# A change to a kernel

A Trainium2 kernel in Tile. Each change is traced through the code before it is run; then its result is given, and at the end why.

## The inputs

From the reference program:

~~~python
D_MODEL = 1024
BATCH = 1
SEQ = 512
DEPTH = 2
HEAD_DIM = 64
ROT_DIM = HEAD_DIM // 4
ROPE_THETA = 500000.0
A_HEADS = (D_MODEL // 2) // (2 * HEAD_DIM)
B_HEADS = (D_MODEL // 2) // HEAD_DIM
KV_LORA = D_MODEL // 4
IDX_HEADS = 4
IDX_DIM = 64
TOPK_MAX = 256
QBLOCK = 128
C_WIDTH = D_MODEL // 2
CONV_W = 3
POOL_WINDOWS = (2, 4, 8, 16)
POOL_WIDTH = D_MODEL // 2
POOL_GROUP = POOL_WIDTH // len(POOL_WINDOWS)
MEM_LEN = 256
X_HEADS = 4
X_HEAD_DIM = D_MODEL // 8
D_FF = 4 * D_MODEL
EPS = 1e-6
N_EVEN = (DEPTH + 1) // 2
N_ODD = DEPTH // 2
EVEN_SPLITS = (A_HEADS * 2 * HEAD_DIM, A_HEADS * 2 * HEAD_DIM, A_HEADS * 2 * HEAD_DIM,
               B_HEADS * HEAD_DIM, KV_LORA, IDX_HEADS * IDX_DIM, IDX_DIM, IDX_HEADS)
EVEN_IN = sum(EVEN_SPLITS)
ODD_SPLITS = (C_WIDTH, C_WIDTH, C_WIDTH, POOL_WIDTH)
ODD_IN = sum(ODD_SPLITS)
DEPTH_2 = 1
MIX_WIDTH = D_MODEL
MLSTM_WIDTH = MIX_WIDTH // 2
ATTN_WIDTH = MIX_WIDTH - MLSTM_WIDTH
MLSTM_HEADS = 4
MLSTM_QKV_BLOCK = 4
def setup_inputs(seed=0):
    out = dict(first_inputs(seed))
    for name, value in second_inputs(seed + 1).items():
        if name != "x":
            out[name + "_2"] = value
    return out
def setup_inputs(seed=0):
    import zlib
    import numpy as np
    out = dict(_drawn_inputs(seed))
    spreads = {}
    factors = {'g_xattn': 8.0,
     'g_mem': 5.953,
     'gq_x': 8.0,
     'gk_x': 8.0,
     'g_kv_b': 5.274,
     'gq_b': 8.0,
     'gk_b': 7.635,
     'g_kidx': 3.253,
     'pool_scale': 3.425,
     'b_ada_2': 6.75,
     'norm1_g_2': 8.0,
     'conv_b_2': 8.0,
     'b_igate_2': 171.256,
     'b_fgate_2': 3.873,
     'mlstm_norm_g_2': 64.0,
     'mlstm_skip_2': 8.0,
     'q_norm_g_2': 8.0,
     'k_norm_g_2': 8.0,
     'rel_bias_2': 8.0,
     'norm2_g_2': 8.0,
     'b_router_2': 22.88}
    for name, (base, spread) in spreads.items():
        noise = np.random.default_rng([zlib.crc32(name.encode()), seed]).standard_normal(out[name].shape)
        drawn = base * np.exp(spread * noise) if base else spread * noise
        out[name] = jnp.asarray(drawn.astype(out[name].dtype))
    for name, factor in factors.items():
        out[name] = (out[name] * factor).astype(out[name].dtype)
    return out
~~~

## The kernel

This version passes the check below. Parts that the changes do not touch are left out, as marked.

~~~python
# ... lines 1 to 6 stand in the diff
from concourse import mybir
from concourse._compat import with_exitstack
F32 = mybir.dt.float32
F32R = mybir.dt.float32r
BF16 = mybir.dt.bfloat16
I32 = mybir.dt.int32
AF = mybir.ActivationFunctionType
OP = mybir.AluOpType
# ... lines 15 to 17 left out
D = 1024
S = 512
KT = D // 128
TT = S // 128
EPS = 1e-6
# ... lines 23 to 25 left out
COLS = (("g_mix", 16), ("g_xattn", 16), ("g_mem", 16), ("g_mlp", 16), ("norm1_g_2", 8), ("norm2_g_2", 8),
# ... lines 27 to 33 left out
def offsets(table):
    o, d = 0, {}
    for nm, n in table:
        d[nm] = (o, n)
# ... lines 38 to 40 left out
ROW, NROW = offsets(ROWS)
class Net:
# ... lines 43 to 53 left out
    def later(self, n, fn):
        self.due.append((self.now + n, fn))
    def tick(self):
        self.now += 1
        while True:
            for j, (t, fn) in enumerate(self.due):
                if t <= self.now:
                    del self.due[j]
                    fn()
                    break
            else:
                return
    def drain(self):
        while self.due:
            self.tick()
    def weave(self, main, *others):
        for _ in main:
            for g in others:
                next(g, None)
            self.tick()
    def evac(self, dst, src, scale=None):
        nc = self.nc
        self.flip ^= 1
        if self.flip:
            if scale is None:
                nc.vector.tensor_copy(dst, src)
            else:
                nc.vector.tensor_scalar(dst, src, scale, None, op0=OP.mult)
        else:
            nc.scalar.activation(dst, src, AF.Copy, scale=1.0 if scale is None else scale)
    def split(self, hi, lo, src, scale=None, eng=None):
        nc = self.nc
        eng = eng or nc.vector
        nc.scalar.activation(hi, src, AF.Copy, scale=1.0 if scale is None else scale)
        h = hi.bitcast(F32)
        if scale is None:
            eng.tensor_tensor(lo, src, h, op=OP.subtract)
        else:
            eng.scalar_tensor_tensor(lo, src, scale, h, op0=OP.mult, op1=OP.subtract)
    def mm3(self, ps, lh, ll, rh, rl, start, stop):
        mm = self.nc.tensor.matmul
        mm(ps, lh, rh, start=start, stop=False)
        mm(ps, lh, rl, start=False, stop=False)
        mm(ps, ll, rh, start=False, stop=stop)
    def bank(self, shape, name):
        return self.ps.tile(shape, F32, tag="mm", name=name, bufs=6)
    def small(self, shape, tag, bufs=None):
        return self.sm.tile(shape, F32, tag=tag, name=tag, bufs=bufs)
    def wload(self, ap, kt, c):
        nc = self.nc
        raw = self.wp.tile([128, kt, c], F32, tag="wr", name="wr", bufs=3)
        o = 0
        for w in ap:
            n = w.shape[1]
            nc.sync.dma_start(raw[:, :, o:o + n], w.rearrange("(k p) c -> p k c", p=128))
            o += n
        hi = self.wp.tile([128, kt, c], F32R, tag="wh", name="wh", bufs=4)
        lo = self.wp.tile([128, kt, c], F32R, tag="wl", name="wl", bufs=4)
        self.wflip ^= 1
        self.split(hi, lo, raw, eng=nc.gpsimd if self.lo_pool and self.wflip else nc.vector)
        return hi, lo
    def log_exp(self):
# ... lines 116 to 125 stand in the diff
        nc.vector.tensor_tensor(t, v, r, op=OP.mult)
        nc.vector.scalar_tensor_tensor(t, t, -0.5, r, op0=OP.mult, op1=OP.mult)
        nc.vector.scalar_tensor_tensor(r, t, 1.5, r, op0=OP.add, op1=OP.mult)
# ... lines 129 to 135 stand in the diff
              for k in range(0, kt, half)]
        for g in range(0, tiles, group):
            ps = {i: self.bank([128, n], "mm_tok") for i in range(g, min(g + group, tiles))}
            for c, (wh, wl) in enumerate(ws):
                for i, p in ps.items():
                    o = slice(i * 128, (i + 1) * 128)
                    for j in range(min(half, kt - c * half)):
                        k = c * half + j
# ... lines 144 to 150 stand in the diff
        for c in range(0, m, per):
            g = min(per, m - c)
            wh, wl = self.wload([w[:, c * 128:(c + g) * 128]], kt, g * 128)
            for j in range(g):
                ps = self.bank([128, n], "mm_feat")
                s = slice(j * 128, (j + 1) * 128)
                for k in order:
                    self.mm3(ps, wh[:, k, s], wl[:, k, s], xh[:, k], xl[:, k], k == order[0], k == order[-1])
                yield c + j, ps
    def transposes(self, blocks, p=128):
        pt = self.ps.tile([128, 4, 128], F32, tag="tp", name="tp")
# ... lines 162 to 176 stand in the diff
            if step:
                step(k)
            self.square(ss, src[:, k], k, even)
        return ss
    def square(self, ss, src, k, even=False):
        nc = self.nc
        if k == 0:
            nc.scalar.activation(ss, src, AF.Square)
        else:
            sq = self.wk.tile(list(ss.shape), F32, tag="sq", name="sq")
            nc.scalar.activation(sq, src, AF.Square)
            (nc.vector if k == KT - 1 or even and k % 2 else nc.gpsimd).tensor_tensor(ss, ss, sq, op=OP.add)
    def norm(self, gcol, row=False, src=None, n=S, xh=None, xl=None, even=False):
        src = self.xT if src is None else src
        if xh is None:
# ... lines 192 to 200 stand in the diff
        for t in range(nt):
# ... lines 202 to 216 stand in the diff
        self.cp = cp = pool("const", bufs=1)
        self.res = pool("res", bufs=1)
        self.sm = pool("small", bufs=3)
        self.ps = pool("ps", bufs=2, space=PSUM)
        self.xs = pool("xs", bufs=1, side="right")
        self.dense = ctx.enter_context(ExitStack())
        self.wk = self.dense.enter_context(tc.tile_pool(name="work", bufs=2, side="right"))
        self.wts()
        self.kvs = ctx.enter_context(ExitStack())
        self.xT = self.res.tile([128, KT, S], F32, name="xT")
        self.par = cp.tile([128, NCOL], F32, name="par")
        nc.scalar.dma_start(self.par, a["par"])
        for k in range(0, KT, 2):
            nc.sync.dma_start(self.xT[:, k:k + 2], a["xT"][k * 128:(k + 2) * 128].rearrange("(k p) s -> p k s", p=128))
        self.ident = cp.tile([128, 128], F32, name="ident")
        nc.scalar.dma_start(self.ident, a["c_ident"])
        self.row = cp.tile([128, NROW], F32, name="row")
        nc.scalar.dma_start(self.row, a["row"].to_broadcast([128, NROW]))
        self.ones = cp.tile([128, 128], F32, name="ones")
        nc.vector.memset(self.ones, 1.0)
        self.identb = cp.tile([128, 128], BF16, name="identb")
        nc.vector.tensor_copy(self.identb, self.ident)
        caus = cp.tile([128, 128], F32, name="causf")
        nc.gpsimd.memset(caus, 0.0)
        nc.gpsimd.affine_select(out=caus, in_=caus, pattern=[[-1, 128]], compare_op=OP.is_ge, fill=NEG,
# ... lines 242 to 247 left out
        for nm, sc in (("gq_a", 0.125), ("gq_b", 0.125), ("q_norm_g_2", 0.125), ("gq_x", 128 ** -0.5),
                       ("g_sub_a", 0.8)):
            g = self.g(nm)
# ... lines 251 to 253 left out
        self.wp = self.dense_w.enter_context(self.tc.tile_pool(name="wts", bufs=3, side="right"))
    def g(self, nm, i=0, n=None):
        r, m = COL[nm]
        n = m if n is None else n
        return self.par[:, r + i * n:r + (i + 1) * n]
    def r(self, nm):
        o, n = ROW[nm]
        return self.row[:, o:o + n]
    def add_x(self, m, ps):
        self.nc.vector.tensor_tensor(self.xT[:, m], self.xT[:, m], ps, op=OP.add)
# ... lines 264 to 305 left out
        if nm in ROW:
# ... lines 307 to 312 left out
    def rope(self, x, nh, c, s, i, vec=False):
        eng = self.nc.vector if vec else self.nc.gpsimd
# ... lines 315 to 321 left out
    def head_norm(self, dst, ps, nh, e, rs, vec=False):
        nc = self.nc
        sq = self.wk.tile([128, nh * e], F32, tag="sq", name="sq")
        sc = 1.0 if rs is None else rs
        nc.scalar.activation(sq, ps, AF.Square, scale=sc)
        if not vec:
            nc.scalar.activation(dst.rearrange("p h e -> p (h e)"), ps, AF.Copy, scale=sc)
        ss = self.small([128, nh], "hn_s")
        nc.vector.tensor_reduce(ss, sq.rearrange("p (h e) -> p h e", h=nh), axis=AX.X, op=OP.add)
        nc.vector.tensor_scalar(ss, ss, 1.0 / e, EPS, op0=OP.mult, op1=OP.add)
        r = self.rsqrt(ss, nh, rs if vec else None)
        src = ps.rearrange("p (h e) -> p h e", h=nh) if vec else dst
        (nc.vector if vec else nc.gpsimd).tensor_tensor(dst, src, r[:, :, None].to_broadcast([128, nh, e]), op=OP.mult)
    def scores(self, qT, kT, n, mask=None, mask_at=0):
        nc = self.nc
        ps = self.bank([128, n], "at_s")
        nc.tensor.matmul(ps, qT, kT, start=True, stop=True)
        if mask is not None:
            nc.tensor.matmul(ps[:, mask_at:], self.identb, mask, start=False, stop=True, skip_group_check=True)
        return ps
    def exp_rows(self, ps, n, sums):
        nc = self.nc
        mx = self.small([128, 1], "sx_m", 6)
        nc.vector.tensor_reduce(mx, ps, axis=AX.X, op=OP.max, negate=True)
        p = self.at.tile([128, n], F32, tag="p", name="p", bufs=8)
        nc.scalar.activation(p, ps, AF.Exp, bias=mx, accum_out=sums)
        return p
    def rows_T(self, p, nk):
        pt = self.transposes([p[:, k * 128:(k + 1) * 128] for k in range(nk)])
        PT = self.at.tile([128, 4, 128], F32, tag="pt", name="pt", bufs=3)
        self.evac(PT[:, 0:nk], pt[:, 0:nk])
        return PT
    def even_mixer(self):
        nc, a = self.nc, self.a
        with ExitStack() as c:
            pool = lambda name, **k: c.enter_context(self.tc.tile_pool(name=name, **k))
# ... lines 358 to 364 stand in the diff
                self.log_exp()
                tab = {nm: self.rope_gain(mp, nm, sin, cos)
                       for nm in ("gq_a", "gk_a", "gq_b", "gk_b", "g_kidx", "one")}
                lv = tp.tile([128, 4, 64], F32, name="lv")
                nc.scalar.dma_start(lv.rearrange("p j e -> p (j e)"), a["lam"].to_broadcast([128, 256]))
# ... lines 370 to 372 left out
                nc.scalar.activation(ls, ls, AF.Exp)
                nc.vector.tensor_scalar(nlam, ls[:, 1:2], ls[:, 0:1], -0.2, op0=OP.subtract, op1=OP.add)
            self.at = pool("mix0a", bufs=2)
# ... lines 376 to 380 left out
            def ckv(i, ps):
                o = slice(i * 128, (i + 1) * 128)
                ck = mp.tile([128, 2, 128], F32, tag="ck", name="ck", bufs=2)
                kk = mp.tile([128, 2, 64], F32, tag="kk", name="kk", bufs=2)
                ss = self.small([128, 2], "hn_s")
                sq = self.wk.tile([128, 320], F32, tag="sq", name="sq")
                nc.scalar.activation(sq[:, 0:256], ps[:, 0:256], AF.Square, scale=rc[:, 0, i:i + 1],
                                     accum_out=ss[:, 0:1])
                nc.scalar.activation(sq[:, 256:], ps[:, 256:320], AF.Square, scale=rc[:, 1, i:i + 1],
                                     accum_out=ss[:, 1:2])
                nc.vector.tensor_scalar(ss, ss, EPS, None, op0=OP.add)
                r = self.rsqrt(ss, 2, rs[:, i:i + 1])
                nc.scalar.activation(ck.rearrange("p j c -> p (j c)"), ps[:, 0:256], AF.Copy, scale=r[:, 0:1])
                nc.scalar.activation(kk[:, 0], ps[:, 256:320], AF.Copy, scale=r[:, 1:2])
                self.rope(kk[:, 0:1], 1, *tab["g_kidx"], i)
                nc.gpsimd.tensor_copy(kk[:, 1:2], kk[:, 0:1])
                def turn():
                    pt = self.transposes([ck[:, 0], ck[:, 1], kk.rearrange("p h e -> p (h e)")])
                    for j in range(2):
                        self.split(ckT[0][:, j, o], ckT[1][:, j, o], pt[:, j], self.g("g_kv_b")[:, j:j + 1])
                    self.evac(kiT[:, o], pt[:, 2], self.g("g_kidx"))
                self.later(2, turn)
            def qi(i, ps):
                q4 = mp.tile([128, 4, 64], F32, tag="ck", name="q4", bufs=2)
                nc.scalar.activation(q4.rearrange("p h e -> p (h e)"), ps[:, 0:256], AF.Copy, scale=rs[:, i:i + 1])
                nc.vector.tensor_scalar(wi[:, i], ps[:, 256:260], rs[:, i:i + 1], 0.0625, op0=OP.mult, op1=OP.mult)
                self.rope(q4, 4, *tab["one"], i)
                def turn():
                    pt = self.transposes([q4[:, 2 * j:2 * j + 2].rearrange("p h e -> p (h e)") for j in range(2)])
# ... lines 410 to 418 stand in the diff
                yield
                isc = [None]
                for i in range(1, TT):
                    n = (i + 1) * 128
                    acc = mp.tile([128, n], F32, name=f"isc{i}")
                    for h in range(4):
                        b = slice(64 * (h % 2), 64 * (h % 2) + 64)
                        ps = self.scores(qiT[b, h // 2, i * 128:n], kiT[b, 0:n], n)
                        r = self.at.tile([128, n], F32, tag="p", name="relu", bufs=8)
# ... lines 428 to 432 left out
                    nc.gpsimd.affine_select(out=acc[:, i * 128:], in_=acc[:, i * 128:], pattern=[[-1, 128]],
                                            compare_op=OP.is_ge, fill=NEG, base=0, channel_multiplier=1)
                    isc.append(acc)
                    yield
                for i in range(1, TT):
                    acc = isc[i]
                    for n in range(16):
# ... lines 440 to 442 left out
                        if n % 2:
                            yield
# ... lines 445 to 447 left out
            def heads(dst, nm, rs_on):
                def done(i, ps):
                    vec = i % 2 == 0
                    t = self.wk.tile([128, 8, 64], F32, tag="hd", name="hd", bufs=4)
                    self.head_norm(t, ps, 8, 64, rs[:, i:i + 1] if rs_on else None, vec)
                    self.rope(t, 8, *tab[nm], i, vec)
                    def turn():
                        pt = self.transposes([t[:, 2 * j:2 * j + 2].rearrange("p h e -> p (h e)") for j in range(4)])
                        self.evac(dst[:, :, i * 128:(i + 1) * 128], pt, self.g(nm))
                    self.later(2, turn)
                return done
            def values(dst, rs_on):
                return lambda i, ps: self.evac(dst[:, i], ps, rs[:, i:i + 1] if rs_on else None)
# ... lines 461 to 476 left out
            def attn_a():
                def norm_a(h, po, r0):
                    oa = self.wk.tile([128, TT, 128], F32, tag="hd", name="oa", bufs=4)
                    nc.scalar.activation(oa, po, AF.Copy)
                    f = self.small([128, TT], "a_v")
                    sq = self.wk.tile([128, TT, 128], F32, tag="sq", name="sq")
# ... lines 483 to 490 left out
                    def turn():
# ... lines 492 to 524 left out
            def attn_b():
                qbT = self.qbT
                for hp in range(4):
                    po = self.bank([128, S], "mm_o")
                    for i in range(TT):
                        n = (i + 1) * 128
                        P = []
# ... lines 532 to 538 left out
            def mix_b(hp, i, po, P):
                n = (i + 1) * 128
                PT = []
                for m, (p, sums) in enumerate(P):
                    rr = self.small([128, 1], "b_r")
                    nc.vector.reciprocal(rr, sums)
                    if m:
                        nc.scalar.activation(p, p, AF.Copy, scale=rr)
# ... lines 547 to 549 left out
                def out():
                    for k in range(i + 1):
                        for m in range(2):
                            e = (2 * hp + m) * 64
                            nc.tensor.matmul(po[64 * m:64 * m + 64, i * 128:n], vb[:, k, e:e + 64], PT[m][:, k],
                                             start=k == 0, stop=k == i, skip_group_check=True)
                    if i == TT - 1:
                        self.split(yh[:, 4 + hp], yl[:, 4 + hp], po)
                self.later(1, out)
            self.weave(proj_a(), steps)
            pb = proj_b()
            aa = attn_a()
            yh = self.xs.tile([128, KT, S], F32R, tag="xh", name="yh")
            yl = self.xs.tile([128, KT, S], F32R, tag="xl", name="yl")
            for j, _ in enumerate(pb):
                next(steps, None)
                if j < 8 or j % 2:
                    next(aa, None)
                self.tick()
            self.weave(aa, steps)
            for _ in steps:
                pass
            fill = iter(())
            if "xa0" in self.stages:
                fill = self.mem_kv(0, mp, ("qaT", "kaT", "va"))
            self.weave(attn_b(), fill)
            for _ in fill:
                self.tick()
            self.drain()
            for m, ps in self.proj_feat(yh, yl, a["w_out_e"][0], KT):
                self.add_x(m, ps)
    def mem_kv(self, l, pool, tags):
        nc, a = self.nc, self.a
        kvp = self.kvs.enter_context(self.tc.tile_pool(name=f"kv{l}", bufs=1, side="right"))
        kT = kvp.tile([128, 4, 256], F32, name=f"kx{l}")
        v = kvp.tile([128, 2, 512], F32, name=f"vx{l}")
        self.kv[l] = kT, v
        memT = pool.tile([128, KT, 256], F32, tag=tags[0], name="memT")
# ... lines 588 to 605 stand in the diff
            pool = lambda name, **k: c.enter_context(self.tc.tile_pool(name=name, **k))
            mp = pool(f"xa{l}", bufs=1)
            self.at = pool(f"xa{l}a", bufs=2)
            tags = ("memT", "mh", "ml")
            if l not in self.kv:
                for _ in self.mem_kv(l, mp, tags):
                    self.tick()
            kT, v = self.kv[l]
# ... lines 614 to 623 stand in the diff
                for hp in range(2):
                    ps = self.bank([128, 2, 256], "at_x")
                    for m in range(2):
                        nc.tensor.matmul(ps[:, m], qT[:, 2 * hp + m, o], kT[:, 2 * hp + m], start=True, stop=True)
                    mx = self.small([128, 2], "sx_m", 6)
                    nc.vector.tensor_reduce(mx, ps, axis=AX.X, op=OP.max, negate=True)
                    p = self.at.tile([128, 2, 256], F32, tag="p", name="p", bufs=4)
                    sums = self.small([128, 2], "a_s", 4)
                    for m in range(2):
                        nc.scalar.activation(p[:, m], ps[:, m], AF.Exp, bias=mx[:, m:m + 1],
# ... lines 634 to 638 left out
                    def turn(p=p, hp=hp):
                        PT = self.rows_T(p.rearrange("p m k -> p (m k)"), 4)
                        def out():
                            for m in range(2):
                                e = (2 * hp + m) * 128
                                for k in range(2):
                                    nc.tensor.matmul(po[:, 2 * hp + m], v[:, k, e:e + 128], PT[:, 2 * m + k],
# ... lines 646 to 670 stand in the diff
        nc, a = self.nc, self.a
        G = 4
        with self.tc.tile_pool(name=f"mlp{l}", bufs=2) as hp, ExitStack() as c:
            self.lo_pool = False
# ... lines 675 to 692 stand in the diff
                pass
            self.lo_pool = True
    def odd_mixer(self):
        nc, a = self.nc, self.a
        with self.tc.tile_pool(name="mix1", bufs=2) as mp:
            cnt = mp.tile([128, 4, 16], F32, name="cnt", bufs=1)
# ... lines 699 to 705 stand in the diff
            def one(c):
                (_, ps), = self.proj_feat(xh, xl, w[:, c * 128:(c + 1) * 128], 1)
                return ps
            for g in range(4):
# ... lines 710 to 716 stand in the diff
                    nc.gpsimd.memset(t[:, 0:step], 0.0)
                    nc.gpsimd.tensor_tensor(t[:, step:], s[:, step:], s[:, :16 + S - step], op=OP.add)
                    s, step = t, step * 2
                p = mp.tile([128, S], F32, tag="g1", name="pooled")
                nc.vector.scalar_tensor_tensor(p, s[:, 16:], 1.0 / win, z[:, 16:], op0=OP.mult, op1=OP.subtract)
                nc.vector.tensor_tensor(p[:, 0:16], s[:, 16:32], cnt[:, g], op=OP.mult)
                nc.vector.tensor_tensor(p[:, 0:16], p[:, 0:16], z[:, 16:32], op=OP.subtract)
                def pooled(g=g, p=p):
                    ps = self.bank([128, S], "mm_p")
                    nc.tensor.matmul(ps, wpool[:, g], p, start=True, stop=True)
                    self.split(yh[:, 4 + g], yl[:, 4 + g], ps, self.g("pool_scale")[:, g:g + 1])
                self.later(2, pooled)
                self.tick()
            cw = self.g("conv_w")
            for c in range(4):
                g1 = mp.tile([128, S], F32, tag="g1", name="g1")
                nc.vector.tensor_tensor(g1, one(4 + c), rb, op=OP.mult)
                self.tick()
                g2 = mp.tile([128, S], F32, tag="g2", name="g2")
                nc.vector.tensor_tensor(g2, one(8 + c), rb, op=OP.mult)
# ... lines 737 to 743 left out
                nc.gpsimd.tensor_tensor(g2, g2, rb, op=OP.mult)
                nc.vector.tensor_tensor(g2, g2, one(c), op=OP.mult)
                self.split(yh[:, c], yl[:, c], g2)
            self.drain()
            for m, ps in self.proj_feat(yh, yl, a["w_out_o"][0], KT):
                self.add_x(m, ps)
    def modulation(self, mp):
# ... lines 751 to 753 left out
        nc.scalar.activation(cT, self.g("c_2"), AF.Exp, scale=-1.0)
# ... lines 755 to 757 left out
        for g in range(3):
            ps = self.bank([128, 512], "mm_ada")
            for k in range(KT):
# ... lines 761 to 766 left out
                yield
            row = mp.tile([1, 2048], F32, tag="mrow", name="mrow")
            for q in range(4):
                self.evac(row[:, q * 512:(q + 1) * 512], ps[32 * q:32 * q + 1])
            yield
            pm = self.ps.tile([128, 16], F32, tag="tp", name="tp_m")
            for j in range(16):
                nc.tensor.matmul(pm[:, j:j + 1], row[:, j * 128:(j + 1) * 128], self.ones[0:1, 0:1],
                                 start=True, stop=True, skip_group_check=True)
            o = slice(16 * g, 16 * g + 16)
            nc.vector.tensor_tensor(mod[:, o], pm, self.g("b_ada_2")[:, o], op=OP.add)
    def norm_mod(self, gcol, i):
        nc = self.nc
# ... lines 780 to 787 stand in the diff
            t = self.wk.tile([128, S], F32, tag="sq", name="nm")
            nc.scalar.activation(t, self.xT[:, k], AF.Copy, scale=gs[:, k:k + 1])
            (nc.gpsimd if k % 2 else nc.vector).tensor_tensor(t, t, rb, op=OP.mult)
            nc.scalar.activation(xh[:, k], t, AF.Identity, bias=sh[:, k:k + 1])
            nc.vector.scalar_tensor_tensor(xl[:, k], t, sh[:, k:k + 1], xh[:, k].bitcast(F32),
                                           op0=OP.add, op1=OP.subtract)
        return xh, xl
    def mixer2(self):
        nc, a, tc = self.nc, self.a, self.tc
        self.log_exp()
        if self.mod is None:
            with tc.tile_pool(name="mod", bufs=1) as p:
                for _ in self.modulation(p):
                    pass
        with ExitStack() as c:
# ... lines 803 to 806 left out
            with tc.tile_pool(name="bias", bufs=1) as bp:
# ... lines 808 to 813 left out
                for j in range(2):
                    ps = self.bank([8, 512], "mm_b")
                    nc.tensor.matmul(ps, rel, hot[:, j * 512:(j + 1) * 512], start=True, stop=True)
                    self.evac(tb[:, j * 512:(j + 1) * 512], ps)
# ... lines 818 to 821 left out
            xh, xl = self.norm_mod(self.g("norm1_g_2"), 0)
# ... lines 823 to 829 left out
            def part(off, nh, first):
                def done(i, ps):
                    o = slice(i * 128, (i + 1) * 128)
                    if off:
                        pg = ps[:, 0:16].rearrange("p (d g h) -> p d g h", d=2, g=2)
                        dg = gt[:, i].rearrange("p (d g h) -> p d g h", d=2, g=2)
# ... lines 836 to 838 left out
                    if nh:
                        t = self.wk.tile([128, nh, 64], F32, tag="hd", name="hd", bufs=4)
                        self.head_norm(t, ps[:, off:off + nh * 64], nh, 64, None)
                        def turn():
# ... lines 843 to 876 left out
            self.drain()
            self.dense_w.close()
            yh = self.y = self.xs.tile([128, KT, S], F32R, tag="xh", name="yh"), \
                self.xs.tile([128, KT, S], F32R, tag="xl", name="yl")
            self.at = c2.enter_context(tc.tile_pool(name="mix2a", bufs=2))
# ... lines 882 to 888 left out
            self.drain()
# ... lines 890 to 895 left out
            self.drain()
# ... lines 897 to 904 left out
    def proj_late(self, xh, xl, w, m, early, late, group=4):
        ps, ws = {}, {}
# ... lines 907 to 920 left out
    def mlstm(self, mp, lp, gt, xm, og):
        nc, a = self.nc, self.a
        E = lp.tile([128, 3, 4, 4], F32, name="E")
        for j, nm in enumerate(("w_q_blk_2", "w_k_blk_2", "w_v_blk_2")):
# ... lines 925 to 930 left out
        for d in range(2):
            s = 1 if d == 0 else -1
            for dst, keep, fill in ((tri, 1.0, 0.0), (negm, 0.0, NEG)):
                nc.gpsimd.memset(dst[:, d], keep)
                nc.gpsimd.affine_select(out=dst[:, d], in_=dst[:, d], pattern=[[s, 128]], compare_op=OP.is_ge,
                                        fill=fill, base=0, channel_multiplier=-s)
# ... lines 937 to 947 left out
        nc.scalar.activation(e, e, AF.Exp, scale=-1.0)
        nc.scalar.activation(ln, e, AF.Ln, bias=1.0)
# ... lines 950 to 967 left out
            t = self.wk.tile([128, S], F32, tag="hd", name="cv", bufs=4)
# ... lines 969 to 995 left out
        for d in range(2):
            conv(1 + d)
            pb = self.bank([4, S], "mm_rb")
# ... lines 999 to 1004 left out
            for n in range(TT):
# ... lines 1006 to 1008 left out
                src = pa[:, o][:, rev]
                dst = mr[:, d, o][:, rev]
# ... lines 1011 to 1036 left out
        yh, yl = self.y
        def head(h):
            nm = lp.tile([128, 2, S], F32, tag="nm", name="nmr", bufs=2)
# ... lines 1040 to 1050 left out
        ready = head(0)
        yield False
        for h in range(4):
            nm, q, k = ready
            P = mp.tile([128, 4, 640], F32, tag="P", name="P")
            hm = lp.tile([128, TT, 128], F32, tag="hm", name="hm")
            ss = self.sm.tile([128, TT], F32, tag="ml_s", name="ml_s")
            def blocks(j, h=h, nm=nm, q=q, k=k, P=P):
                ps = self.bank([128, S], "at_g")
                nc.tensor.matmul(ps, k[:, j * 128:(j + 1) * 128], q, start=True, stop=True)
                for d in range(2):
                    for t in (range(j + 1) if d else range(j, TT)):
                        x = nm[:, d, t * 128:(t + 1) * 128]
                        b = t if d else t + 1
                        dst = P[:, j, b * 128:(b + 1) * 128]
# ... lines 1066 to 1075 left out
            def read(t, h=h, P=P, hm=hm, ss=ss):
# ... lines 1077 to 1090 left out
                sq = lp.tile([128, 128], F32, tag="zd", name="sqh", bufs=2)
                nc.scalar.activation(sq, hm[:, t], AF.Square, accum_out=ss[:, t:t + 1])
            def finish(h=h, hm=hm, ss=ss):
# ... lines 1094 to 1097 left out
                def turn():
                    pt = self.transposes([hm[:, t] for t in range(TT)])
                    y = self.wk.tile([128, S], F32, tag="hd", name="ym", bufs=4)
# ... lines 1101 to 1109 left out
            if h < 3:
                ready = head(h + 1)
# ... lines 1112 to 1117 left out
    def dilated(self, qT, kT, v, tbd):
        nc, at = self.nc, self.at
        yh, yl = self.y
        d = tbd[:]
        tr = {}
        for hp in range(4):
            for m in range(2):
                tr[hp, m] = at.tile([128, 896], F32, tag="tr", name="tr", bufs=4)
# ... lines 1126 to 1141 left out
            for i in range(TT):
# ... lines 1143 to 1147 left out
                for m in range(2):
# ... lines 1149 to 1152 left out
                    nc.vector.tensor_tensor_reduce(p[m], ps, tr[hp, m][:, s], 1.0, -3e38, OP.add, OP.max, mx[:, m:m + 1])
                nc.vector.tensor_scalar(mx, mx, -1.0, None, op0=OP.mult)
                for m in range(2):
                    nc.scalar.activation(p[m], p[m], AF.Exp, bias=mx[:, m:m + 1], accum_out=sums[:, m:m + 1])
# ... lines 1157 to 1159 left out
                nc.scalar.activation(p[1], p[1], AF.Copy, scale=rr[:, 1:2])
                self.later(3, lambda u=(hp, i, p, po): turns(*u))
                yield
    def moe(self):
        nc, a, tc, ctx = self.nc, self.a, self.tc, self.ctx
        E, CAP, NW = 16, 64, (11, 1, 3)
        if self.mod is None:
            with tc.tile_pool(name="mod", bufs=1) as p:
                for _ in self.modulation(p):
                    pass
# ... lines 1170 to 1175 left out
        wr = mo.tile([128, KT, E], F32, name="wr_r")
# ... lines 1177 to 1181 left out
        pb = self.bank([128, KT * E], "mm_rb")
        nc.tensor.matmul(pb, self.ones, wr.rearrange("p k e -> p (k e)"), start=True, stop=True)
        bias = mo.tile([128, E], F32, name="rbias")
        nc.vector.tensor_reduce(bias, pb.rearrange("p (k e) -> p e k", k=KT), axis=AX.X, op=OP.add)
# ... lines 1186 to 1189 left out
        yield
        pl = self.bank([128, S], "mm_r")
        ss = self.wk.tile([128, S], F32, tag="ss", name="ss", bufs=1)
        for k in range(KT):
            self.square(ss, self.xT[:, k], k)
            yield
        for k in range(KT):
# ... lines 1197 to 1203 stand in the diff
        early = ctx.enter_context(ExitStack())
        wpool.append(early.enter_context(tc.tile_pool(name="expwc", bufs=NW[2], side="right")))
        raw = ep.tile([128, S], F32, tag="hid", name="lraw")
        nc.vector.tensor_copy(raw, pl)
# ... lines 1208 to 1210 left out
        nc.vector.tensor_tensor(lg, lg, rs[:, :, None].to_broadcast([128, TT, E]), op=OP.mult)
# ... lines 1212 to 1215 left out
        nc.scalar.activation(lg, lg, AF.Exp)
# ... lines 1217 to 1220 left out
        pt = self.bank([E, S], "mm_a")
        for t in range(TT):
            nc.tensor.transpose(pt[:, t * 128:(t + 1) * 128], aff[:, t], self.ident)
# ... lines 1224 to 1226 left out
        for _ in range(CAP // 8):
# ... lines 1228 to 1233 left out
        pt = self.bank([128, TT, E], "mm_k")
        for t in range(TT):
            nc.tensor.transpose(pt[:, t], q[:, t * 128:(t + 1) * 128], self.ident[:E, :E])
        qt = mo.tile([128, TT, E], F32, name="qt")
        nc.vector.tensor_copy(qt, pt)
        hh = self.xs.tile([128, TT, D], F32R, tag="xh", name="hh2")
        hl = self.xs.tile([128, TT, D], F32R, tag="xl", name="hl2")
        for t in range(TT):
            for k in range(0, KT, 4):
                pt = self.transposes([self.xT[:, k + j, t * 128:(t + 1) * 128] for j in range(4)])
                pt = pt.rearrange("p j c -> p (j c)")
                raw = ep.tile([128, 512], F32, tag="hid", name="raw")
                o = slice(k * 128, (k + 4) * 128)
# ... lines 1247 to 1286 left out
        def block(b, pool):
            nonlocal xg, G, parts
            xg = pool.tile([128, KT, 256], F32, tag="xg", name="xg", bufs=1)
            G = ep.tile([128, TT, 4, CAP], F32R, tag="G", name="G")
# ... lines 1291 to 1293 left out
        for e in range(E):
# ... lines 1295 to 1299 left out
            for f in range(0, 2048, 1024):
# ... lines 1301 to 1313 left out
                for i in range(2):
                    hid = ep.tile([128, 512], F32, tag="hid", name="hid")
# ... lines 1316 to 1329 left out
            cols = [slice(0, D)] if e < E - 1 else [slice(0, 512), slice(512, 768), slice(768, D)]
            for c in cols:
# ... lines 1332 to 1344 left out
                yh = ep2.tile([128, n], F32R, tag="yh", name="yeh")
                yl = ep2.tile([128, n], F32R, tag="yl", name="yel")
# ... lines 1347 to 1364 left out
def bucket_table():
    half, exact = 16, 8
# ... lines 1367 to 1390 left out
    for nm, n in COLS:
# ... lines 1392 to 1402 left out
    out.update((nm, f(nm)) for nm in (*inputs, *CONSTS) if nm not in used)
# ... lines 1404 to 1420 left out
~~~

## The check

Each version is built for the chip and then run in the instruction-level simulator with its race detector on. The run must end, and the outputs must be finite and agree with the reference within bounds. A version can fail by a data race, a semaphore race, a deadlock, NaN or inf, wrong values, a read of memory that it has not written, or a refusal by the build. The simulator fills memory that was never written with NaN and refuses most reads of bytes that still belong to an earlier tile. Tile gives a tile its slot at its first write; tiles of one tag take their slots in the order in which the code first writes them, while other ready work may be reordered; a deadlock over slots is found when the kernel is built. The race detector takes semaphore waits and drains, with what follows from them, as order. Queue order serves between TensorE's matmuls and transposes, except in the row-tile case below; on another engine it does not order a compute instruction's write after an earlier compute instruction's read, whatever the distance. It also counts as data races, when nothing orders them, two engines on one PSUM bank and 32-partition quadrant, reads included; two matmuls from different row tiles of one tiling mode into one bank and quadrant; and two Pool instructions in which different Q7 cores both read or both write the same 16 partitions, the cores being counted from each operand's start partition. A wait on an engine's compute instruction covers its earlier compute instructions. Most reads of SBUF or PSUM bytes last written under another tensor's name are refused, padding included.

## Change 1, to the kernel above

~~~diff
--- before.py
+++ after.py
@@ -1,6 +1,7 @@
 import math
 from collections import deque
 from contextlib import ExitStack
+from types import SimpleNamespace
 import numpy as np
 import concourse.bass as bass
 import concourse.tile as tile
@@ -116,10 +117,10 @@
         self.tc.keep_in_program_order(self.nc.scalar.add_instruction(mybir.InstLoadActFuncSet(
             name=self.nc.get_next_instruction_name(), act_func_set_id=6, engine=mybir.EngineType.Activation,
             ins=[], outs=[])))
-    def rsqrt(self, v, n, scale=None):
+    def rsqrt(self, v, n, scale=None, dst=None):
         nc = self.nc
         p = v.shape[0]
-        r = self.sm.tile([p, n], F32, tag="rq_r", name="rq_r")
+        r = dst if dst is not None else self.sm.tile([p, n], F32, tag="rq_r", name="rq_r")
         t = self.sm.tile([p, n], F32, tag="rq_t", name="rq_t")
         nc.scalar.activation(t, v, AF.Ln)
         nc.scalar.activation(r, t, AF.Exp, scale=-0.5)
@@ -129,7 +130,7 @@
         if scale is not None:
             nc.vector.tensor_scalar(r, r, scale, None, op0=OP.mult)
         return r
-    def proj_tok(self, xh, xl, w, n, done, tiles=TT, kt=KT, group=TT):
+    def proj_tok(self, xh, xl, w, n, done, tiles=TT, kt=KT, group=TT, norm=None, at=2):
         half = max(1, CH // n)
         w = w if isinstance(w, list) else [w]
         ws = [self.wload([v[k * 128:min(k + half, kt) * 128] for v in w], min(half, kt - k), n)
@@ -144,7 +145,10 @@
                         self.mm3(p, xh[:, k, o], xl[:, k, o], wh[:, j], wl[:, j], k == 0, k == kt - 1)
                     if c == len(ws) - 1:
                         done(i, p)
-                yield
+                    if norm and at == 0:
+                        norm.rest()
+                    at -= 1
+                    yield
     def proj_feat(self, xh, xl, w, m, kt=KT, n=S, order=None):
         order = order or range(kt)
         per = max(1, CH // (kt * 128))
@@ -162,15 +166,6 @@
         for j, b in enumerate(blocks):
             self.nc.tensor.transpose(pt[:, j, :p], b, self.ident[:p, :p])
         return pt
-    def bcast_rows(self, cols, n=TT):
-        nc = self.nc
-        dg = self.wk.tile([128, n, 128], F32, tag="ss", name="diag", bufs=1)
-        for t in range(n):
-            nc.vector.tensor_scalar(dg[:, t], self.ident, cols[:, t:t + 1], None, op0=OP.mult)
-        pb = self.bank([128, n * 128], "mm_bc")
-        for t in range(n):
-            nc.tensor.matmul(pb[:, t * 128:(t + 1) * 128], self.ones, dg[:, t], start=True, stop=True)
-        return pb
     def squares(self, src, n=S, step=None, even=False):
         ss = self.wk.tile([128, n], F32, tag="ss", name="ss", bufs=1)
         for k in range(KT):
@@ -192,9 +187,15 @@
             xh = self.xs.tile([128, KT, n], F32R, tag="xh", name="xh")
             xl = self.xs.tile([128, KT, n], F32R, tag="xl", name="xl")
         ss = self.squares(src, n, lambda k: self.split(xh[:, k], xl[:, k], src[:, k], gcol[:, k:k + 1]), even)
-        rs, rb = self.rms_cols(ss, n, row)
-        return xh, xl, rs, rb
-    def rms_cols(self, ss, n, row):
+        late = SimpleNamespace()
+        def rest():
+            if row:
+                late.rb = self.rms_rows(ss, n)
+            else:
+                late.rs = self.rms_cols(ss, n)
+        late.rest = rest
+        return xh, xl, late
+    def rms_cols(self, ss, n=S):
         nc = self.nc
         nt = n // 128
         pc = self.ps.tile([128, nt], F32, tag="tp", name="tp_c")
@@ -202,15 +203,22 @@
             nc.tensor.matmul(pc[:, t:t + 1], ss[:, t * 128:(t + 1) * 128], self.ones[:, 0:1], start=True, stop=True)
         v = self.small([128, nt], "rs_v")
         nc.vector.tensor_scalar(v, pc, 1.0 / D, EPS, op0=OP.mult, op1=OP.add)
-        r = self.rsqrt(v, nt)
         rs = self.small([128, nt], "rs_c", 2)
-        nc.vector.tensor_copy(rs, r)
-        rb = None
-        if row:
-            pb = self.bcast_rows(rs, nt)
-            rb = self.wk.tile([128, n], F32, tag="rb", name="rb", bufs=1)
-            nc.scalar.copy(rb, pb)
-        return rs, rb
+        return self.rsqrt(v, nt, dst=rs)
+    def rms_rows(self, ss, n=S):
+        nc = self.nc
+        pb = self.bank([128, n], "mm_bc")
+        nc.tensor.matmul(pb, self.ones, ss, start=True, stop=True)
+        v = self.wk.tile([128, n], F32, tag="ss", name="rv", bufs=1)
+        r = self.wk.tile([128, n], F32, tag="rb", name="rb", bufs=1)
+        t = self.wk.tile([128, n], F32, tag="sq", name="rt")
+        nc.vector.tensor_scalar(v, pb, 1.0 / D, EPS, op0=OP.mult, op1=OP.add)
+        nc.scalar.activation(t, v, AF.Ln)
+        nc.scalar.activation(r, t, AF.Exp, scale=-0.5)
+        nc.vector.tensor_tensor(t, v, r, op=OP.mult)
+        nc.vector.scalar_tensor_tensor(t, t, -0.5, r, op0=OP.mult, op1=OP.mult)
+        nc.vector.scalar_tensor_tensor(r, t, 1.5, r, op0=OP.add, op1=OP.mult)
+        return r
     def setup(self):
         nc, tc, ctx, a = self.nc, self.tc, self.ctx, self.a
         pool = lambda name, **k: ctx.enter_context(tc.tile_pool(name=name, **k))
@@ -358,7 +366,7 @@
             self.mp = mp = pool("mix0", bufs=1)
             w = a["w_in_e"][0]
             self.log_exp()
-            xh, xl, rs, _ = self.norm(self.g("g_mix", 0, 8), even=True)
+            xh, xl, late = self.norm(self.g("g_mix", 0, 8), even=True)
             nlam = mp.tile([128, 1], F32, name="nlam")
             with self.tc.tile_pool(name="mix0t", bufs=1) as tp:
                 sin, cos = self.rope_tables(tp)
@@ -410,9 +418,16 @@
                     self.evac(qiT[:, :, i * 128:(i + 1) * 128], pt[:, 0:2])
                 self.later(1, turn)
             rc = mp.tile([128, 2, TT], F32, name="rc")
-            nc.vector.tensor_scalar(rc[:, 0], rs, 1.0 / 16, None, op0=OP.mult)
-            nc.vector.tensor_scalar(rc[:, 1], rs, 1.0 / 8, None, op0=OP.mult)
-            self.weave(self.proj_tok(xh, xl, [w[:, 2048:2304], w[:, 2560:2624]], 320, ckv))
+            def rest():
+                nonlocal rs
+                late.rest()
+                rs = mp.tile([128, TT], F32, name="rs0")
+                nc.vector.tensor_copy(rs, late.rs)
+                nc.vector.tensor_scalar(rc[:, 0], rs, 1.0 / 16, None, op0=OP.mult)
+                nc.vector.tensor_scalar(rc[:, 1], rs, 1.0 / 8, None, op0=OP.mult)
+            rs = None
+            self.weave(self.proj_tok(xh, xl, [w[:, 2048:2304], w[:, 2560:2624]], 320, ckv,
+                                     norm=SimpleNamespace(rest=rest), at=6))
             self.weave(self.proj_tok(xh, xl, [w[:, 2304:2560], w[:, 2624:2628]], 260, qi))
             sel = [self.caus]
             def select():
@@ -588,18 +603,18 @@
         nc.sync.dma_start(memT, a["memT"].rearrange("(k p) s -> p k s", p=128))
         mh = pool.tile([128, KT, 256], F32R, tag=tags[1], name="mh")
         ml = pool.tile([128, KT, 256], F32R, tag=tags[2], name="ml")
-        _, _, rs, _ = self.norm(self.g("g_mem", l, 8), src=memT, n=256, xh=mh, xl=ml)
+        _, _, late = self.norm(self.g("g_mem", l, 8), src=memT, n=256, xh=mh, xl=ml)
         yield
         def keys(i, ps):
             t = self.wk.tile([128, 4, 128], F32, tag="hd", name="hd", bufs=4)
-            self.head_norm(t, ps, 4, 128, rs[:, i:i + 1])
+            self.head_norm(t, ps, 4, 128, late.rs[:, i:i + 1])
             def turn():
                 pt = self.transposes([t[:, j] for j in range(4)])
                 self.evac(kT[:, :, i * 128:(i + 1) * 128], pt, self.g("gk_x", l, 1))
             self.later(2, turn)
-        yield from self.proj_tok(mh, ml, a["wkv_x"][l][:, 0:512], 512, keys, tiles=2)
+        yield from self.proj_tok(mh, ml, a["wkv_x"][l][:, 0:512], 512, keys, tiles=2, norm=late, at=4)
         yield from self.proj_tok(mh, ml, a["wkv_x"][l][:, 512:1024], 512,
-                                 lambda i, ps: self.evac(v[:, i], ps, rs[:, i:i + 1]), tiles=2)
+                                 lambda i, ps: self.evac(v[:, i], ps, late.rs[:, i:i + 1]), tiles=2)
     def cross(self, l):
         nc, a = self.nc, self.a
         with ExitStack() as c:
@@ -614,10 +629,11 @@
             fill = iter(())
             if l == 0 and "xa1" in self.stages:
                 fill = self.mem_kv(1, mp, tags)
-            xh, xl, rs, _ = self.norm(self.g("g_xattn", l, 8))
+            xh, xl, late = self.norm(self.g("g_xattn", l, 8))
             qT = mp.tile([128, 4, S], F32, name="qxT")
             yh = mp.tile([128, 4, S], F32R, name="yxh")
             yl = mp.tile([128, 4, S], F32R, name="yxl")
+            ready = set()
             def attend(i):
                 o = slice(i * 128, (i + 1) * 128)
                 po = self.bank([128, 4, 128], "mm_o")
@@ -646,25 +662,43 @@
                                                      start=k == 0, stop=k == 1, skip_group_check=True)
                             if hp == 1:
                                 self.split(yh[:, :, o], yl[:, :, o], po)
+                                ready.add(i)
                         self.later(1, out)
                     self.later(1 + hp, turn)
             def query(i, ps):
                 t = self.wk.tile([128, 4, 128], F32, tag="hd", name="hd", bufs=4)
-                self.head_norm(t, ps, 4, 128, rs[:, i:i + 1])
+                self.head_norm(t, ps, 4, 128, late.rs[:, i:i + 1], vec=i % 2 == 1)
                 def turn():
                     pt = self.transposes([t[:, j] for j in range(4)])
                     self.evac(qT[:, :, i * 128:(i + 1) * 128], pt, self.g("gq_x", l, 1))
                     self.later(1, lambda: attend(i))
-                self.later(1, turn)
-            self.weave(self.proj_tok(xh, xl, a["wq_x"][l], 512, query, group=1))
+                self.later(2, turn)
+            def project(half):
+                o = slice(half * 256, half * 256 + 256)
+                if half == 0:
+                    ws.extend(self.wload([a["wo_x"][l][:, c * 256:(c + 1) * 256]], 4, 256) for c in range(4))
+                for m in range(KT):
+                    wh, wl = ws[m // 2]
+                    ps = self.bank([128, 256], "mm_feat")
+                    for k in range(4):
+                        self.mm3(ps, wh[:, k, m % 2 * 128:(m % 2 + 1) * 128], wl[:, k, m % 2 * 128:(m % 2 + 1) * 128],
+                                 yh[:, k, o], yl[:, k, o], k == 0, k == 3)
+                    nc.vector.tensor_tensor(self.xT[:, m, o], self.xT[:, m, o], ps, op=OP.add)
+                    yield
+            self.weave(self.proj_tok(xh, xl, a["wq_x"][l], 512, query, group=1, norm=late))
+            ws = []
+            first = project(0)
             while self.due:
-                next(fill, None)
+                if next(fill, self) is self and ready >= {0, 1}:
+                    next(first, None)
                 self.tick()
             for _ in fill:
                 self.tick()
             self.drain()
-            for m, ps in self.proj_feat(yh, yl, a["wo_x"][l], KT, kt=4):
-                self.add_x(m, ps)
+            for _ in first:
+                pass
+            for _ in project(1):
+                pass
         if l == 1:
             self.kvs.close()
     def mlp(self, l):
@@ -675,18 +709,31 @@
             fill = iter(())
             if l == 1 and "mix2" in self.stages:
                 fill = self.modulation(c.enter_context(self.tc.tile_pool(name="mod", bufs=1)))
-            xh, xl, _, rb = self.norm(self.g("g_mlp", l, 8), row=True)
-            for f in range(0, 32, G):
-                hh = hp.tile([128, G, S], F32R, tag="hh", name="hh")
-                hl = hp.tile([128, G, S], F32R, tag="hl", name="hl")
-                for j, ps in self.proj_feat(xh, xl, a["w_up"][l][:, f * 128:(f + G) * 128], G):
-                    t = self.wk.tile([128, S], F32, tag="sq", name="up")
-                    nc.vector.tensor_tensor(t, ps, rb, op=OP.mult)
-                    u = self.wk.tile([128, S], F32, tag="hd", name="up2", bufs=4)
-                    nc.vector.scalar_tensor_tensor(u, t, 0.0, t, op0=OP.max, op1=OP.mult)
-                    self.split(hh[:, j], hl[:, j], u)
-                for m, ps in self.proj_feat(hh, hl, a["w_down"][l][f * 128:(f + G) * 128], KT, kt=G):
+            xh, xl, late = self.norm(self.g("g_mlp", l, 8), row=True)
+            up = self.proj_feat(xh, xl, a["w_up"][l], 32)
+            hid = {}
+            def act(f, ps):
+                g, j = divmod(f, G)
+                if j == 0:
+                    hid[g] = [hp.tile([128, G, S], F32R, tag=nm, name=nm) for nm in ("hh", "hl")]
+                t = self.wk.tile([128, S], F32, tag="sq", name="up")
+                nc.vector.tensor_tensor(t, ps, late.rb, op=OP.mult)
+                u = self.wk.tile([128, S], F32, tag="hd", name="up2", bufs=4)
+                nc.vector.scalar_tensor_tensor(u, t, 0.0, t, op0=OP.max, op1=OP.mult)
+                self.split(hid[g][0][:, j], hid[g][1][:, j], u)
+            for g in range(32 // G):
+                for f in range(G * g + (g > 0), min(G * g + G + 1, 32)):
+                    _, ps = next(up)
+                    if f == 0:
+                        late.rest()
+                    self.later(2, lambda u=(f, ps): act(*u))
+                    self.tick()
+                if g == 32 // G - 1:
+                    self.drain()
+                for m, ps in self.proj_feat(*hid[g], a["w_down"][l][g * G * 128:(g + 1) * G * 128], KT, kt=G):
                     self.add_x(m, ps)
+                    if m == 0:
+                        self.tick()
                     if m % 2:
                         next(fill, None)
             for _ in fill:
@@ -699,7 +746,7 @@
             nc.sync.dma_start(cnt, a["c_cnt"][None].to_broadcast([128, 4, 16]))
             wpool = mp.tile([128, 4, 128], F32, name="wpool", bufs=1)
             nc.sync.dma_start(wpool, a["w_pool"][0].rearrange("g c d -> c g d"))
-            xh, xl, _, rb = self.norm(self.g("g_mix", 1, 8), row=True)
+            xh, xl, late = self.norm(self.g("g_mix", 1, 8), row=True)
             yh = mp.tile([128, KT, S], F32R, name="yh1", bufs=1)
             yl = mp.tile([128, KT, S], F32R, name="yl1", bufs=1)
             w = a["w_in_o"][0]
@@ -710,7 +757,11 @@
                 win = 2 << g
                 z = mp.tile([128, 16 + S], F32, tag="z", name="z")
                 nc.gpsimd.memset(z[:, 0:16], 0.0)
-                nc.vector.tensor_tensor(z[:, 16:], one(12 + g), rb, op=OP.mult)
+                ps = one(12 + g)
+                if g == 0:
+                    late.rest()
+                    rb = late.rb
+                nc.vector.tensor_tensor(z[:, 16:], ps, rb, op=OP.mult)
                 s, step = z, 1
                 while step < win:
                     t = mp.tile([128, 16 + S], F32, tag=f"zs{step % 3}", name="zs")
@@ -780,8 +831,7 @@
         sh, sc = self.mod[:, i * 8:i * 8 + 8], self.mod[:, i * 8 + 8:i * 8 + 16]
         gs = self.small([128, 8], "gs", 1)
         nc.vector.scalar_tensor_tensor(gs, sc, 1.0, gcol, op0=OP.add, op1=OP.mult)
-        ss = self.squares(self.xT)
-        _, rb = self.rms_cols(ss, S, True)
+        rb = self.rms_rows(self.squares(self.xT))
         xh = self.xs.tile([128, KT, S], F32R, tag="xh", name="xh")
         xl = self.xs.tile([128, KT, S], F32R, tag="xl", name="xl")
         for k in range(KT):
@@ -1197,7 +1247,7 @@
             j = k % 4
             nc.tensor.matmul(pl[32 * j:32 * j + 32], wg[:, k], self.xT[:, k], start=k < 4, stop=k >= 4,
                              skip_group_check=True, tile_position=(0, 32 * j))
-        rs, _ = self.rms_cols(ss, S, False)
+        rs = self.rms_cols(ss)
         self.dense.close()
         ep = pool("exp", 2, side="right")
         wpool.append(pool("expwb", NW[1], side="right"))
~~~

### Trace

1. Hunks in order.
 - `SimpleNamespace` is imported.
 - `rsqrt` gains `dst`.
 - `proj_tok` gains `norm`, `at`, and its yield moves from once per chunk c to once per (c, i).
 - `bcast_rows` goes.
 - `norm` returns `late`, whose `rest()` emits the reduction later.
 - `rms_cols` writes straight into an `rs_c` tile. New `rms_rows` uses one `mm` bank and the tags `ss`, `rb`, `sq`.
 - `even_mixer` wraps `rest` and adds tile `rs0`.
 - `mem_kv` reads `late.rs`.
 - `cross` gets `ready`, a two-half output projection with four held weight tiles, `vec` on odd tiles and `later(2, turn)`.
 - `mlp` runs the up projection ahead by one and delays `act` by two ticks.
 - `odd_mixer`, `norm_mod` and `moe` take the new calls.

2. Is `rest()` emitted before the first `done` reads its result? `done` runs when `c == len(ws) - 1`; `rest` runs after step `at`+1. The value of `CH` is left out, but it is bounded. With `group=1` the query projection keeps all its weight pairs live in `bufs=4`, so 512·half chunks need half ≥ 2, that is `CH` ≥ 1024. The new output weights of 4×256 = 1024 elements fit that size.
 - With `CH` = 1024 and n=320, half = 3 and there are chunks of 3, 3, 2. The first `done` is step 9 and `at=6` fires after step 7.
 - Keys: n=512, half = 2, four chunks, two tiles. The first `done` is step 7 and `at=4` fires after step 5.
 - Query: `group=1`, first `done` at step 4, and `at=2` fires after step 3.
 All three have `rs` assigned in time. The defaults look chosen for exactly this size; a `CH` of 1280 or more would break the first, and nothing printed suggests it.

3. Does `nonlocal rs` bind? `rs = None` stands in `even_mixer` itself, so `ckv`, `qi`, `heads` and `values` share that cell. `rs0` is written by `tensor_copy(rs, late.rs)` before `rc` is formed from it. `rc` is allocated before and written only in `rest`. Every reader comes in a later `done`.

4. `rms_rows`. `pb` = ones.T @ ss puts the partition sum on all 128 rows, 512 fp32, one bank. `v` takes tag `ss` with `bufs=1`, the slot of the tile the matmul reads. Could that lock? `v`'s first write reads `pb`, so it already follows the only remaining reader of `ss`; the slot is free by then. `t` is written by Ln, read by Exp, then rewritten by the vector engine. `r` gets r·(1.5 − 0.5·v·r²), the same Newton step as `rsqrt`. One PSUM input only, all operands fp32. The value equals the old `rb`.

5. Between `norm` and `rest`, does another `ss` tile intervene? In `cross`, `fill` first advances after the query weave, so `rest` is past. In `even_mixer`, `mem_kv` starts only after the projections. `rope_tables` is left out; a tile of that tag there would wait for `rest`'s matmul, and nothing printed makes that matmul wait for the tables.

6. `rsqrt` with `dst`: r is written by Exp and finished in place, with no scale. `rs_c` has two slots. Users are the even norm (copied to `rs0` and done), the memory norms, the cross norm and `moe`, in sequence, at most two alive.

7. `cross`: `ws.extend(self.wload(...))` takes all four `wh`/`wl` slots until `project(1)`. If `mem_kv(1)` called `wload` after that, its tiles would wait on slots freed by `project(1)`, whose banks come later in the `mm` order: a cycle. Does it? `if next(fill, self) is self and ready >= {0, 1}` gives `self` only when `fill` is exhausted, since its yields are None. If the due list empties first, `for _ in fill` ends it before `for _ in first`. No load follows while the four are held. For l = 1 `fill` is empty, also fine.

8. Does `project(0)` read written bytes? Its columns 0:256 are tiles 0 and 1. `ready.add(i)` follows `self.split(yh[:, :, o], ...)` in the closure for hp == 1. `project(1)` follows `drain()`, so tiles 2 and 3 are split. Weight index `ws[m // 2]` with `m % 2 * 128` walks 8 output tiles over 4×256 columns. xT halves are each added once per m. The residual is complete.

9. `vec=i % 2 == 1` in `query`: squares are scaled by rs, r is scaled by rs, and dst = ps·r. This matches the other path's Copy by rs then times r.

10. `mlp`, by ticks. g=0 issues f=0..4. f=0 is due at tick 2 and fires in the tick after f=1; after f=4, acts 0..3 have run, so `hid[0]` is full. The tick at m == 0 runs act(4), which makes `hid[1]`. g=1 issues 5..8 and its acts reach 7. g=7 issues 29..31; act 28 ran in g=6's m == 0 tick, and `drain` runs 29..31. `rest()` comes at f=0, ahead of every `act`. Live banks: about three up, one for modulation, one or two down, within six. `hh`, `hl` have two slots; `hid[2]` is first written after the down pass of `hid[0]` is emitted.

11. The finer yield drives `for j, _ in enumerate(pb)` with `aa`. There yh shares tag `xh` with the normed input that the query-B projection still reads. Can an early yh split hold `tp` slots while that projection waits for `mm` banks behind attention scores? The order inside `proj_b` and the delays in `attn_a` are left out, so this stays a possibility without proof. `j < 8 or j % 2` throttles the attention after eight yields.

12. Ticks after a `done` never become fewer: the last tile of the last chunk still has one tick, and earlier tiles have more. So delayed transposes are emitted no later than before, relative to their projection's end.

13. `odd_mixer`: `rb` is set at g == 0 before z uses it, and the conv part comes later. `norm_mod` has `rb` before its loop. `moe` calls `rms_cols(ss)` before `dense.close()`, with its result in the small pool.

14. Weighing. No printed line gives a wrong value or an unwritten read. The riskiest new access is the held weights in `cross`, closed by `next(fill, self) is self`. The remaining risk is a build-time slot cycle in the even mixer, through unseen lines. The forecast is a pass, with deadlock as the likeliest alternative.

Verdict before the run: it passes the check (chance of passing: 72 in 100).

### Result

The version passed the check.

## Why change 1 passed

A near version deadlocked:

~~~text
DeadlockException: Deadlock detected!
Tile wr_3781 (needed by I-3782, InstDMACopy from kernel.py::109) is waiting for a slot of tag 'wr' (without tag= or offset=, a tile's tag is its name) of pool 'wts' (bufs=3); all of that tag's slots are held by wr_3763, wr_3769, wr_3775.
Tile wh_3765 (needed by I-3767, InstActivation from kernel.py::88) is waiting for a slot of tag 'wh' (without tag= or offset=, a tile's tag is its name) of pool 'wts' (bufs=4); all of that tag's slots are held by wh_3680, wh_3686, wh_3692, wh_3698.
If the tiles on a line above must be live at the same time, raise bufs= for their tag or give some of them another tag.
[cut]
~~~

From that version to this one:

~~~diff
--- before.py
+++ after.py
@@ -686,5 +686,5 @@
                     nc.vector.tensor_tensor(self.xT[:, m, o], self.xT[:, m, o], ps, op=OP.add)
                     yield
-            self.weave(self.proj_tok(xh, xl, a["wq_x"][l], 512, query, group=1, norm=late), fill)
+            self.weave(self.proj_tok(xh, xl, a["wq_x"][l], 512, query, group=1, norm=late))
             ws = []
             first = project(0)
~~~

The riskiest place is where `fill` (`mem_kv`) starts in `cross`, because both it and the query projection need weight slots. With `group=1`, `proj_tok` keeps all its weight tiles for all four token tiles. At n=512 the message fits four pairs: `wh_3680`, `wh_3686`, `wh_3692`, `wh_3698` fill the tag's four slots.

The near version passed `fill` to `self.weave(...)`. That emits the keys' `wload` between query matmuls, so `wh_3765` waits on slots that only the query's last tile frees. Three raw tiles then fill `wr`, and `wr_3781` waits too.

The closing half is cut from the message. Likely it is tag `mm`: tiles of one tag are first written in code order, so later query banks stand behind the keys' bank, whose first matmul needs `wh_3765`.

This version's `self.weave(self.proj_tok(xh, xl, a["wq_x"][l], 512, query, group=1, norm=late))` emits every query matmul before `fill` loads anything. The four output weights are safe in the same way: `project(0)` starts only once `fill` is exhausted, by `next(fill, self) is self` or after `for _ in fill`. The rule is the code's `bufs` together with Tile's order within a tag. The near version's program was never built, so nothing reached a chip.

The trace in hindsight. The forecast was right. Step 5 names the deciding order ("`fill` first advances after the query weave") but uses it only for the `ss` tag; step 7 finds the same kind of cycle for the output weights, not for the query's own four pairs.

Step 10's "`drain` runs 29..31" is false: acts 29 and 30 run in the ticks after f=30 and f=31, so `drain` runs only 31. Step 12's "emitted no later than before" is false for the query: with `group=1` its yields per tile are unchanged while `later(1, turn)` became `later(2, turn)`, one tick later.

Step 2 inferred `CH` ≥ 1024 from `bufs=4` and counted with 1024; the four held `wh` tiles agree. Steps 5 and 11 rested on left-out lines; the pass settles both doubts about slots.

To carry over. When a generator that loads weights is woven into a projection that keeps its weight tiles across several groups, count the slots of the weight tag over both, and check whether the later banks of the projection must queue behind the other generator's bank.
